# A change to a kernel

A Trainium2 kernel in Tile. Each change is traced through the code before it is run; then its result is given, and at the end why.

## The reference

~~~python
import jax, jax.numpy as jnp
from jax import lax
import numpy as np
D_MODEL = 1024
BATCH = 1
SEQ = 1024
DEPTH = 1
D_MIX = D_MODEL
HEAD_DIM = 64
ATTN_WIDTH = D_MIX // 2
CONV_WIDTH = D_MIX - ATTN_WIDTH
N_HEADS = ATTN_WIDTH // HEAD_DIM
N_KV_HEADS = 2
GQA_GROUP = N_HEADS // N_KV_HEADS
KV_WIDTH = N_KV_HEADS * HEAD_DIM
N_CONV_GROUPS = CONV_WIDTH // HEAD_DIM
WINDOW = 128
CONV_K = 3
IN_WIDTH = ATTN_WIDTH + 2 * KV_WIDTH + 3 * CONV_WIDTH
N_KEYS = 128
N_EXPERTS = N_KEYS * N_KEYS
PEER_HEADS = 8
PEER_TOPK = 16
D_KEY = 256
D_HALF = D_KEY // 2
PEER_CHUNK = 128
EPS = 1e-6
NEG = -1e30
kernel_name = "hybrid_swa_sink_shortconv_peer_adaln"
def rms_norm(x, g):
    x32 = x.astype(jnp.float32)
    y = x32 * lax.rsqrt(jnp.mean(x32 * x32, axis=-1, keepdims=True) + EPS)
    return (y * g.astype(jnp.float32)).astype(x.dtype)
def head_rms_norm(x, g, n_groups):
    shp = x.shape
    xh = x.reshape(shp[:-1] + (n_groups, HEAD_DIM))
    y = rms_norm(xh, g.reshape(n_groups, HEAD_DIM))
    return y.reshape(shp)
def modulate(h, shift, scale):
    return h * (1 + scale[:, None, :]) + shift[:, None, :]
def sliding_window_sink_attention(q, k, v, sinks):
    bsz, s_len = q.shape[0], q.shape[1]
    nb = s_len // WINDOW
    qb = q.reshape(bsz, nb, WINDOW, N_KV_HEADS, GQA_GROUP, HEAD_DIM)
    kb = k.reshape(bsz, nb, WINDOW, N_KV_HEADS, HEAD_DIM)
    vb = v.reshape(bsz, nb, WINDOW, N_KV_HEADS, HEAD_DIM)
    def with_prev(t):
        prev = jnp.pad(t[:, :-1], ((0, 0), (1, 0), (0, 0), (0, 0), (0, 0)))
        return jnp.concatenate([prev, t], axis=2)
    kk, vv = with_prev(kb), with_prev(vb)
    s = jnp.einsum('bnqkgd,bnjkd->bnkgqj', qb, kk).astype(jnp.float32) * (HEAD_DIM ** -0.5)
    qi = jnp.arange(WINDOW)[:, None]
    kj = jnp.arange(2 * WINDOW)[None, :]
    diff = qi + WINDOW - kj
    rel_ok = (diff >= 0) & (diff < WINDOW)
    blk = jnp.arange(nb)[:, None, None]
    valid = rel_ok[None] & ((blk > 0) | (kj[None] >= WINDOW))
    s = jnp.where(valid[None, :, None, None], s, NEG)
    sink = sinks.astype(jnp.float32).reshape(N_KV_HEADS, GQA_GROUP)[None, None, :, :, None, None]
    m = jnp.maximum(jnp.max(s, axis=-1, keepdims=True), sink)
    e = jnp.exp(s - m)
    p = e / (jnp.sum(e, axis=-1, keepdims=True) + jnp.exp(sink - m))
    o = jnp.einsum('bnkgqj,bnjkd->bnqkgd', p.astype(v.dtype), vv)
    return o.reshape(bsz, s_len, ATTN_WIDTH)
def short_gated_conv(b_gate, c_gate, u, conv_w):
    z = c_gate * u
    zp = jnp.pad(z, ((0, 0), (CONV_K - 1, 0), (0, 0)))
    s_len = z.shape[1]
    conv = zp[:, 0:s_len] * conv_w[0] + zp[:, 1:s_len + 1] * conv_w[1] + zp[:, 2:s_len + 2] * conv_w[2]
    return b_gate * conv
def peer_layer(h, w_query, peer_keys1, peer_keys2, peer_u, peer_v):
    bsz, s_len, d = h.shape
    t = bsz * s_len
    hf = h.reshape(t, d)
    q = (hf @ w_query).reshape(t, PEER_HEADS, D_KEY)
    s1 = jnp.einsum('thd,hnd->thn', q[..., :D_HALF], peer_keys1).astype(jnp.float32)
    s2 = jnp.einsum('thd,hnd->thn', q[..., D_HALF:], peer_keys2).astype(jnp.float32)
    v1, i1 = lax.top_k(s1, PEER_TOPK)
    v2, i2 = lax.top_k(s2, PEER_TOPK)
    cand = (v1[..., :, None] + v2[..., None, :]).reshape(t, PEER_HEADS, PEER_TOPK * PEER_TOPK)
    sc, ci = lax.top_k(cand, PEER_TOPK)
    e1 = jnp.take_along_axis(i1, ci // PEER_TOPK, axis=-1)
    e2 = jnp.take_along_axis(i2, ci % PEER_TOPK, axis=-1)
    idx = e1 * N_KEYS + e2
    gates = jax.nn.softmax(sc, axis=-1).astype(h.dtype)
    nchunk = t // PEER_CHUNK
    hc = hf.reshape(nchunk, PEER_CHUNK, d)
    ic = idx.reshape(nchunk, PEER_CHUNK, PEER_HEADS, PEER_TOPK)
    gc = gates.reshape(nchunk, PEER_CHUNK, PEER_HEADS, PEER_TOPK)
    def chunk_fn(args):
        hx, ix, gx = args
        u = peer_u[ix]
        a = jax.nn.gelu(jnp.einsum('td,thkd->thk', hx, u), approximate=False)
        vsel = peer_v[ix]
        return jnp.einsum('thk,thkd->td', gx * a, vsel)
    out = lax.map(chunk_fn, (hc, ic, gc))
    return out.reshape(bsz, s_len, d)
def setup_inputs(seed: int = 0) -> dict:
    key = jax.random.key(seed)
    ks = jax.random.split(key, 20)
    D = D_MODEL
    f32 = jnp.float32
    return {
        "x": jax.random.normal(ks[0], (BATCH, SEQ, D), f32),
        "c": jax.random.normal(ks[1], (BATCH, D), f32),
        "w_ada": jax.random.normal(ks[2], (D, 6 * D), f32) * D ** -0.5,
        "b_ada": jax.random.normal(ks[3], (6 * D,), f32) * 0.02,
        "norm1_g": 1.0 + 0.02 * jax.random.normal(ks[4], (D,), f32),
        "w_in": jax.random.normal(ks[5], (D, IN_WIDTH), f32) * D ** -0.5,
        "b_in": jax.random.normal(ks[6], (IN_WIDTH,), f32) * 0.02,
        "attn_sinks": jax.random.normal(ks[7], (N_HEADS,), f32) * 0.5,
        "conv_w": jax.random.normal(ks[8], (CONV_K, CONV_WIDTH), f32) * CONV_K ** -0.5,
        "attn_out_g": 1.0 + 0.02 * jax.random.normal(ks[9], (ATTN_WIDTH,), f32),
        "conv_out_g": 1.0 + 0.02 * jax.random.normal(ks[10], (CONV_WIDTH,), f32),
        "w_out": jax.random.normal(ks[11], (D_MIX, D), f32) * D_MIX ** -0.5,
        "b_out": jax.random.normal(ks[12], (D,), f32) * 0.02,
        "norm2_g": 1.0 + 0.02 * jax.random.normal(ks[13], (D,), f32),
        "w_query": jax.random.normal(ks[14], (D, PEER_HEADS * D_KEY), f32) * D ** -0.5,
        "peer_keys1": jax.random.normal(ks[15], (PEER_HEADS, N_KEYS, D_HALF), f32) * D_HALF ** -0.5,
        "peer_keys2": jax.random.normal(ks[16], (PEER_HEADS, N_KEYS, D_HALF), f32) * D_HALF ** -0.5,
        "peer_u": jax.random.normal(ks[17], (N_EXPERTS, D), f32) * D ** -0.5,
        "peer_v": jax.random.normal(ks[18], (N_EXPERTS, D), f32) * PEER_HEADS ** -0.5,
        "final_g": 1.0 + 0.02 * jax.random.normal(ks[19], (D,), f32),
    }
def reference(x, c, w_ada, b_ada, norm1_g, w_in, b_in, attn_sinks, conv_w, attn_out_g,
              conv_out_g, w_out, b_out, norm2_g, w_query, peer_keys1, peer_keys2,
              peer_u, peer_v, final_g):
    bsz, s_len, _ = x.shape
    for _layer in range(DEPTH):
        ada = jax.nn.silu(c) @ w_ada + b_ada
        shift1, scale1, gate1, shift2, scale2, gate2 = jnp.split(ada, 6, axis=-1)
        h = modulate(rms_norm(x, norm1_g), shift1, scale1)
        proj = h @ w_in + b_in
        o1 = ATTN_WIDTH
        o2 = o1 + KV_WIDTH
        o3 = o2 + KV_WIDTH
        o4 = o3 + CONV_WIDTH
        o5 = o4 + CONV_WIDTH
        q = proj[..., :o1].reshape(bsz, s_len, N_HEADS, HEAD_DIM)
        k = proj[..., o1:o2].reshape(bsz, s_len, N_KV_HEADS, HEAD_DIM)
        v = proj[..., o2:o3].reshape(bsz, s_len, N_KV_HEADS, HEAD_DIM)
        b_gate = proj[..., o3:o4]
        c_gate = proj[..., o4:o5]
        u_conv = proj[..., o5:]
        attn = head_rms_norm(sliding_window_sink_attention(q, k, v, attn_sinks), attn_out_g, N_HEADS)
        conv = head_rms_norm(short_gated_conv(b_gate, c_gate, u_conv, conv_w), conv_out_g, N_CONV_GROUPS)
        mix = jnp.concatenate([attn, conv], axis=-1) @ w_out + b_out
        x = x + gate1[:, None, :] * mix
        h2 = modulate(rms_norm(x, norm2_g), shift2, scale2)
        x = x + gate2[:, None, :] * peer_layer(h2, w_query, peer_keys1, peer_keys2, peer_u, peer_v)
    return rms_norm(x, final_g)
_drawn_inputs = setup_inputs
def setup_inputs(seed=0):
    import zlib
    import numpy as np
    out = dict(_drawn_inputs(seed))
    spreads = {}
    factors = {'norm1_g': 2.99,
     'b_in': 2.671,
     'attn_sinks': 173.701,
     'attn_out_g': 14.636,
     'conv_out_g': 14.258,
     'b_out': 10.459,
     'norm2_g': 10.682,
     'final_g': 21.519}
    for name, (base, spread) in spreads.items():
        noise = np.random.default_rng([zlib.crc32(name.encode()), seed]).standard_normal(out[name].shape)
        drawn = base * np.exp(spread * noise) if base else spread * noise
        out[name] = __import__('jax').numpy.asarray(drawn.astype(out[name].dtype))
    for name, factor in factors.items():
        out[name] = (out[name] * factor).astype(out[name].dtype)
    return out
~~~

## The kernel

This version passes the check below. Parts that the changes do not touch are left out, as marked.

~~~python
# ... lines 1 to 5 stand in the diff
from concourse.masks import make_identity
from concourse._compat import with_exitstack
F32 = mybir.dt.float32
F32R = mybir.dt.float32r
BF16 = mybir.dt.bfloat16
I32 = mybir.dt.int32
U32 = mybir.dt.uint32
AF = mybir.ActivationFunctionType
ALU = mybir.AluOpType
PSUM = bass.MemoryType.PSUM
P = 128
T = 1024
D = 1024
NT = T // P
NC = D // P
NK = 128
# ... lines 22 to 24 left out
SPARSE = [2, 6, 7]
DENSE = [0, 1, 3, 4, 5]
DENSE_CH = [(0, 3), (3, 2)]
GROUPS = [[0, 1, 2], [3, 4, 5], [6, 7]]
ND = len(DENSE)
WD = ND * P
TG = 32
NTG = WD // TG
CB = 4
# ... lines 34 to 41 left out
V_BIN = 48
# ... lines 43 to 50 left out
class Beside:
    def __init__(self, gen):
        self.gen, self.due, self.done = gen, 0.0, 0
    def run(self, cost, rate):
        self.due += cost * rate
        while self.due >= 1.0 and self.gen is not None:
            self.due -= 1.0
            self.done += 1
            if next(self.gen, None) is None:
                self.gen = None
    def rest(self):
        while self.gen is not None:
            self.run(1.0, 1.0)
# ... lines 64 to 82 left out
):
    nc = tc.nc
    cst = ctx.enter_context(tc.tile_pool(name="cst", bufs=1))
    dr = ctx.enter_context(tc.tile_pool(name="dr", bufs=1, space=bass.MemoryType.DRAM))
    ident = cst.tile([P, P], F32, name="ident")
# ... lines 88 to 96 left out
    sc = cst.tile([P, NC], F32, name="sc")
    nc.scalar.activation(sc, vec[:, V_C : V_C + NC], AF.Silu)
    acol = cst.tile([P, 48], F32, name="acol")
    A1 = cst.tile([P, NC], F32, name="A1")
    A2 = cst.tile([P, NC], F32, name="A2")
    gb = cst.tile([P, NC], F32, name="gb")
    zc = cst.tile([P, 4, 2], F32, name="zc")
    nc.vector.memset(zc, 0.0)
    hDH = cst.tile([P, NC, WD], F32R, name="hDH")
    hDL = cst.tile([P, NC, WD], F32R, name="hDL")
    x1_d = [dr.tile([P, D], F32, name=f"x1d{i}") for i in range(NT)]
    h2_d = {i: dr.tile([P, D], F32, name=f"h2d{i}") for i in SPARSE}
    a2_d = dr.tile([1, D], F32, name="a2_d")
    g2_d = dr.tile([1, D], F32, name="g2_d")
    s2_d = dr.tile([1, D], F32, name="s2_d")
    G_d = dr.tile([NTG, P, NK * TG], F32, name="G_d")
    idx = {}
    gates = {}
    def rms_rstd(srcs, dst, junk_pool, name):
        n = len(srcs)
        ss = cst.tile([P, n], F32, tag="ss", name=f"ss_{name}", bufs=2)
        for i, s in enumerate(srcs):
            junk = junk_pool.tile([P, D], BF16, tag="junk", name=f"junk_{name}{i}")
            nc.scalar.activation(junk, s, AF.Square, accum_out=ss[:, i : i + 1])
        rt = cst.tile([P, n], F32, tag="rt", name=f"rt_{name}", bufs=2)
        nc.scalar.activation(rt, ss, AF.Sqrt, scale=1.0 / D, bias=eps)
        nc.vector.reciprocal(dst, rt)
    def top16(vals, v, ix):
        nc.vector.max(v[:, 0:8], vals)
        nc.vector.max_index(ix[:, 0:8], v[:, 0:8], vals)
        nc.vector.match_replace(vals, v[:, 0:8], vals, LOW)
        nc.vector.max(v[:, 8:16], vals)
# ... lines 129 to 136 stand in the diff
        ps_t = pctx.enter_context(tc.tile_pool(name="ps_t", bufs=4, space=PSUM, reuse_waits="tile"))
        def bank(which, name):
            return (ps_a if which == "a" else ps_t).tile([P, 512], F32, tag="b", name=name)
        NS = 1 + max(len(g) for g in GROUPS)
        kT = fs.tile([P, NS * P], F32, name="kT")
        vt = fs.tile([P, NS, P], F32, name="vt")
        mask = fs.tile([P, 2 * P], F32, name="mask")
# ... lines 144 to 156 left out
        for i in range(7):
            pt = bank("t", f"selT_ps{i}")
            nc.tensor.transpose(pt[:14, :P], sel[:, i, :], ident)
            nc.vector.tensor_copy(selT[:, i, :], pt[:14, :P])
        iotaA = sl_.tile([P, 16, 64], BF16, name="iotaA")
# ... lines 162 to 164 left out
        class Weights:
            def __init__(self, key):
                self.src = [(w_in, k) for k in range(18)] + [(w_out, k) for k in range(NC)]
                self.src += [(w_query, k) for k in range(16)]
                self.key, self.at, self.ready = key, 0, []
# ... lines 170 to 192 left out
        class Front:
            def __init__(self, tiles, chunks, hH, hL, key):
                self.tiles, self.hH, self.hL, self.fp, self.key = tiles, hH, hL, None, key
                self.n = len(tiles)
                self.W = self.n * P
                self.chunks = [(a * P, n * P, a, n) for a, n in chunks]
                self.weights = Weights(key)
                self.cost = sum(24 * (w / 2350.0 + 0.014) for _, w, _, _ in self.chunks)
            def tmp(self, name):
                return self.fp.tile([P, self.W + 2], F32, tag="t", name=name, bufs=5)
            def sq(self, name):
                return self.fp.tile([P, 512], F32, tag="s", name=name, bufs=4)
            def big(self, name):
                return self.fp.tile([P, 8 * self.W], F32, tag="big", name=name, bufs=2)
            def lin(self, name):
                parts = self.weights.take()
                res = []
                for o, w, a, n in self.chunks:
                    ps = bank("a", f"lin_{self.key}{name}_{a}")
                    k = 0
                    for q, (H, L) in enumerate(parts):
                        for wt, h in ((H, self.hH), (H, self.hL), (L, self.hH)):
                            for c in range(NC // 2):
                                nc.tensor.matmul(
                                    ps[:, :w], wt[:, c, :], h[:, q * (NC // 2) + c, o : o + w],
                                    start=(k == 0), stop=(k == 3 * NC - 1),
                                )
# ... lines 220 to 260 stand in the diff
            def att_scores(self, j, qo):
                i = self.tiles[j]
                q0 = j * P
                lo = 0 if i > 0 else P
                wd = 2 * P - lo
                k0 = j * P if i > 0 else P
                def small(tag):
                    return cst.tile([P, 8], F32, tag=tag, name=f"{tag}{i}", bufs=2)
                mx = small("mx")
                S = []
                for m2 in range(2):
                    for kv in range(2):
                        ps = bank("t", f"S{i}_{m2}{kv}")
                        pr = slice(64 * kv, 64 * kv + 64)
                        for jj in range(2):
                            nc.tensor.matmul(
                                ps[:, jj * 256 : jj * 256 + wd],
# ... lines 278 to 283 left out
                        for jj in range(2):
                            h = 4 * kv + 2 * m2 + jj
                            nc.vector.tensor_tensor_reduce(
                                s[:, jj, lo:],
                                ps[:, jj * 256 : jj * 256 + wd],
# ... lines 289 to 291 left out
                                ALU.add,
# ... lines 293 to 316 left out
            def att_out(self, j, qo, S):
# ... lines 318 to 320 left out
                for kv in range(2):
                    for half in halves:
                        pt = bank("t", f"pT{i}_{kv}{half}")
# ... lines 324 to 340 left out
            def head_norm(self, mixr, m0, m1):
                key, n, W, nm = self.key, self.n, self.W, m1 - m0
                if nm > 1:
                    sq = self.big(f"sq{key}{m0}")[:, : nm * W]
                else:
                    sq = self.tmp(f"sq{key}{m0}")[:, :W]
                sq = sq.rearrange("p (m t) -> p m t", m=nm)
                ps = bank("a", f"hss{key}{m0}")
                for j in range(n):
                    tk = slice(j * P, (j + 1) * P)
                    nc.scalar.activation(sq[:, :, tk], mixr[:, m0:m1, tk], AF.Square)
                    for m in range(nm):
                        nc.tensor.matmul(
                            ps[:, j * 16 : j * 16 + 2 * nm], sq[:, m, tk], sel[:, m, : 2 * nm],
                            start=(m == 0), stop=(m == nm - 1),
                        )
                hc = fp_small(f"hc{key}{m0}")
                src = ps[:, : n * 16].rearrange("p (j h) -> p j h", h=16)[:, :, : 2 * nm]
                hv = hc[:, : n * 16].rearrange("p (j h) -> p j h", h=16)[:, :, : 2 * nm]
                nc.scalar.activation(hv, src, AF.Sqrt, scale=1.0 / 64, bias=eps)
                nc.vector.reciprocal(hv, hv)
                pt = bank("t", f"hT{key}{m0}")
                for j in range(n):
                    nc.tensor.transpose(
                        pt[: 2 * nm, j * P : (j + 1) * P], hc[:, j * 16 : j * 16 + 2 * nm], ident
                    )
                hr = self.fp.tile([16, W], F32, tag="hr", name=f"hr{key}{m0}")
                nc.scalar.copy(hr[: 2 * nm, :], pt[: 2 * nm, :W])
                for m in range(nm):
                    pb = bank("t", f"hb{key}_{m0 + m}")
                    nc.tensor.matmul(pb[:, :W], selT[: 2 * nm, m, :], hr[: 2 * nm, :], start=True, stop=True)
                    nc.vector.scalar_tensor_tensor(
# ... lines 373 to 379 stand in the diff
                    next(pre)
                    next(pre)
                    modulate1()
# ... lines 383 to 391 stand in the diff
                    nc.vector.tensor_copy(kT[:, :P], kT[:, prev * P : (prev + 1) * P])
                    nc.vector.tensor_copy(vt[:, 0, :], vt[:, prev, :])
                for blk in range(6):
                    bias = vec[:, V_BIN + blk : V_BIN + blk + 1]
                    if blk == B_K + 1:
                        vT = self.tmp(f"vT{key}")
                    res = self.lin(f"in{blk}")
                    yield "p", 0.9 * self.cost
                    for sl, ps, a, nn in res:
                        if blk < 4:
                            nc.scalar.activation(mixr[:, blk, sl], ps, AF.Identity, bias=bias)
                        elif blk == B_K:
                            o = P + sl.start
                            nc.scalar.activation(kT[:, o : o + nn * P], ps, AF.Identity, bias=bias)
                        else:
                            nc.scalar.activation(vT[:, sl], ps, AF.Identity, bias=bias)
                            pt = bank("t", f"vt{key}{a}")
                            for i in range(nn):
                                nc.tensor.transpose(
                                    pt[:, i * P : (i + 1) * P], vT[:, (a + i) * P : (a + i + 1) * P], ident
                                )
                            nc.scalar.copy(
                                vt[:, 1 + a : 1 + a + nn, :].rearrange("p a b -> p (a b)"), pt[:, : nn * P]
                            )
                    yield "p", 0.1 * self.cost
                pend = None
                nxt = 0
                for cb in range(4):
                    for kind in range(3):
                        blk = 6 + 3 * cb + kind
                        at = 3 * cb + kind
# ... lines 423 to 427 left out
                        bias = vec[:, V_BIN + blk : V_BIN + blk + 1]
# ... lines 429 to 460 left out
                while extra:
                    extra.pop(0)()
                self.head_norm(mixr, 7, 8)
                for m in range(8):
                    self.put(m, mixr[:, m, :])
                yield "p", 3.0
                x1 = self.load_x("x1")
                ss8 = cst.tile([P, n, NC], F32, tag="ss8", name=f"ss8_{key}")
                for m in range(NC):
                    o = self.tmp(f"os{key}_{m}")
                    res = self.lin(f"o{m}")
                    yield "p", 0.9 * self.cost
                    for sl, ps, a, nn in res:
                        nc.scalar.activation(
                            o[:, sl], ps, AF.Identity, scale=acol[:, 16 + m : 17 + m], bias=gb[:, m : m + 1]
                        )
                        pt = bank("t", f"oT{key}_{m}_{a}")
                        for i in range(nn):
                            nc.tensor.transpose(
                                pt[:, i * P : (i + 1) * P], o[:, (a + i) * P : (a + i + 1) * P], ident
                            )
                        xs = x1[:, a : a + nn, m * P : (m + 1) * P]
                        nc.vector.tensor_tensor(
                            xs, xs, pt[:, : nn * P].rearrange("p (a b) -> p a b", b=P), op=ALU.add
                        )
                        for i in range(n):
                            junk = gs.tile([P, D], BF16, tag="junk", name=f"junk2{key}_{m}_{i}")
                            nc.scalar.activation(
                                junk[:, :P], xs[:, i, :], AF.Square, accum_out=ss8[:, i, m : m + 1]
                            )
                    yield "p", 0.1 * self.cost
                rstd2 = cst.tile([P, n], F32, tag="rstd2", name=f"rstd2_{key}")
                ss2 = cst.tile([P, n], F32, tag="ss2", name=f"ss2_{key}")
                nc.vector.tensor_reduce(ss2, ss8, axis=mybir.AxisListType.X, op=ALU.add)
                nc.scalar.activation(ss2, ss2, AF.Sqrt, scale=1.0 / D, bias=eps)
# ... lines 496 to 501 stand in the diff
                if gathered:
                    bc = self.big(f"bc{key}")
                    nc.sync.dma_start(bc[:, 0:D], a2_d[0].partition_broadcast(P))
                    nc.sync.dma_start(bc[:, D : 2 * D], s2_d[0].partition_broadcast(P))
                    for j, i in gathered:
                        nc.vector.tensor_tensor(x1[:, j, :], x1[:, j, :], bc[:, 0:D], op=ALU.mult)
                        nc.vector.tensor_tensor(x1[:, j, :], x1[:, j, :], bc[:, D : 2 * D], op=ALU.add)
# ... lines 509 to 523 stand in the diff
                        pk = bank("t", f"pk{key}_{hs}_{a}")
                        for i in range(nn):
                            nc.tensor.matmul(
                                pk[:, i * P : (i + 1) * P],
                                qq[:, (a + i) * P : (a + i + 1) * P],
                                ky,
                                start=True,
                                stop=True,
                            )
                        nc.scalar.copy(S[:, sl], pk[:, : nn * P])
                    h, s = hs // 2, hs % 2
                    for j, i in enumerate(self.tiles):
                        if hs == 0:
                            tb[i] = sl_.tile([P, 2, 16, 8], BF16, tag="tb", name=f"tb{i}", bufs=ND)
                        if s == 0:
                            tvs[j] = sl_.tile([P, 2, 16], F32, tag=f"tv{j}", name=f"tv{i}_{h}", bufs=2)
                        ti = sl_.tile([P, 16], U32, tag="ti", name=f"ti{i}_{hs}", bufs=4)
                        top16(S[:, j * P : (j + 1) * P], tvs[j][:, s, :], ti)
                        nc.gpsimd.tensor_copy(tb[i][:, s, :, h], ti)
# ... lines 543 to 550 stand in the diff
                scv[i] = sl_.tile([P, 8, 16], F32, tag="scv", name=f"scv{i}", bufs=ND)
# ... lines 552 to 565 stand in the diff
            if i in SPARSE:
                gt = cst.tile([P, P], F32, tag="gates", name=f"gates{i}", bufs=len(SPARSE))
            else:
                gt = sl_.tile([P, P], F32, tag="gatesd", name=f"gates{i}")
            g3 = gt.rearrange("p (k h) -> p h k", h=8)
            nc.vector.tensor_tensor(g3, sc_, sc_[:, :, 0:1].to_broadcast([P, 8, 16]), op=ALU.subtract)
            nc.scalar.activation(gt, gt, AF.Exp)
            gsu = sl_.tile([P, 8], F32, tag="gs", name=f"gs{i}")
            nc.vector.tensor_reduce(gsu, g3, axis=mybir.AxisListType.X, op=ALU.add)
            nc.vector.reciprocal(gsu, gsu)
            gk = gt.rearrange("p (k h) -> p k h", h=8)
            nc.vector.tensor_tensor(gk, gk, gsu.unsqueeze(1).to_broadcast([P, 16, 8]), op=ALU.mult)
            gates[i] = gt
            cu = sl_.tile([P, P], U32, tag="cu", name=f"cu{i}")
            nc.vector.tensor_copy(cu.rearrange("p (k h) -> p k h", h=8), ci[i].rearrange("p h k -> p k h"))
            t0 = sl_.tile([P, P], U32, tag="t0", name=f"t0_{i}")
            nc.vector.tensor_scalar(t0, cu, 56.0, None, op0=ALU.add)
            nc.vector.tensor_scalar(t0, t0, 3, None, op0=ALU.logical_shift_right)
            fa = sl_.tile([P, P], F32, tag="fa", name=f"fa{i}")
            nc.vector.tensor_scalar(fa, t0, 8.0, 0.0, op0=ALU.subtract, op1=ALU.max)
            t1 = sl_.tile([P, P], F32, tag="t1", name=f"t1_{i}")
            nc.vector.tensor_scalar(t1, cu, 72.0, 0.0, op0=ALU.subtract, op1=ALU.max)
            ca = sl_.tile([P, P], BF16, tag="ca", name=f"ca{i}")
            nc.vector.tensor_tensor(ca, fa, t1, op=ALU.add)
# ... lines 590 to 593 left out
            cb = sl_.tile([P, P], BF16, tag="cb", name=f"cb{i}")
            nc.vector.tensor_tensor(cb, fa, t1, op=ALU.add)
            ef = []
            for s, cc in ((0, ca), (1, cb)):
                e = sl_.tile([P, P], F32, tag=f"e{s}", name=f"e{i}{s}")
                for q in range(2):
                    sl = slice(64 * q, 64 * q + 64)
# ... lines 601 to 627 left out
        def ada_col(n, acc):
            pt = bank("t", f"ada_c{n}")
# ... lines 630 to 639 left out
        def modulate1(fp):
            for n in range(4):
                ada_col(n, ada_acc(fp, n))
            nc.vector.scalar_tensor_tensor(
                A1, acol[:, 8:16], 1.0, vec[:, V_N1 : V_N1 + NC], op0=ALU.add, op1=ALU.mult
            )
        def ada_rest(fp, n):
            acc = ada_acc(fp, n)
            hs = slice((n % 2) * 512, (n % 2) * 512 + 512)
# ... lines 649 to 671 left out
        def dense_gates(gg, tiles):
            for i in tiles:
                yield from dense_gates1(gg, i)
        def dense_gates1(gg, i):
            e1, e2 = select(i)
            yield 10.0
            pt = bank("t", f"eT{i}")
# ... lines 679 to 685 left out
            for tg in range(P // TG):
                stg = gg.tile([P, NK, TG], F32, tag="stg", name=f"stg{i}_{tg}", bufs=2)
                for q in range(TG // 4):
# ... lines 689 to 713 left out
                    ps = bank("t", f"G{i}_{t0}")
# ... lines 715 to 730 left out
        def finish(i, acc):
            g2 = row(f"g2{i}")
            nc.sync.dma_start(g2, g2_d[0].partition_broadcast(P))
            xr = row(f"xr{i}")
            nc.sync.dma_start(xr, x1_d[i])
            yield
            yield
            nc.vector.tensor_tensor(acc, acc, g2, op=ALU.mult)
            yield
            nc.vector.tensor_tensor(acc, acc, xr, op=ALU.add)
            fg = row(f"fg{i}")
            nc.sync.dma_start(fg, final_g.partition_broadcast(P))
            yield
            ss = cst.tile([P, 1], F32, tag="ssf", name=f"ssf{i}", bufs=2)
            junk = gs.tile([P, D], BF16, tag="junk", name=f"junkf{i}")
            nc.scalar.activation(junk, acc, AF.Square, accum_out=ss)
            nc.scalar.activation(ss, ss, AF.Sqrt, scale=1.0 / D, bias=eps)
            yield
            yield
            r = cst.tile([P, 1], F32, tag="rf", name=f"rf{i}", bufs=2)
            nc.vector.reciprocal(r, ss)
            nc.vector.scalar_tensor_tensor(fg, acc, r, fg, op0=ALU.mult, op1=ALU.mult)
            yield
            nc.sync.dma_start(out[i * P : (i + 1) * P, :], fg)
        def choose(i):
            e1, e2 = select(i)
            ix = cst.tile([P, P], I32, tag="idx", name=f"idx{i}", bufs=len(SPARSE))
            nc.vector.scalar_tensor_tensor(ix, e1, 128.0, e2, op0=ALU.mult, op1=ALU.add)
            idx[i] = ix
        def sparse_experts():
            CH = 8
            nch = P // CH
            order, at = [], {}
            after = dict(zip(SPARSE, SPARSE[1:]))
            for i in SPARSE:
# ... lines 766 to 771 left out
                for c in range(nch):
                    last = order.index((i, "u", c * CH + CH - 1))
# ... lines 774 to 777 left out
            rows, hs, h2, acc, av, wv = [], {}, {}, {}, {}, {}
            fin = []
            def do(what, i, c):
                sl = slice(c * CH, c * CH + CH)
# ... lines 782 to 791 left out
            def gather(n):
# ... lines 793 to 807 left out
            for n, (i, which, j) in enumerate(order):
                while sent < n + len(rows_in):
                    gather(sent)
# ... lines 811 to 819 left out
                elif j == 0:
                    acc[i] = ps_g.tile([P, D], F32, tag="acc", name=f"acc{i}")
                    nc.vector.tensor_scalar(acc[i], t, wv[i][:, 0:1], None, op0=ALU.mult)
                else:
                    nc.vector.scalar_tensor_tensor(
                        acc[i], t, wv[i][:, j : j + 1], acc[i], op0=ALU.mult, op1=ALU.add
# ... lines 826 to 828 left out
                if which == "v" and j == P - 1:
                    fin.append(finish(i, acc[i]))
                elif fin and next(fin[0], 1) == 1:
                    fin.pop(0)
                yield 1.0
            for _ in fin[0]:
                yield 1.0
        def front(q, hH, hL):
            return Front(GROUPS[q], [(0, len(GROUPS[q]))], hH, hL, f"g{q}")
        fronts = [
# ... lines 839 to 885 stand in the diff
        Vr = {}
        Wp = {}
        Vp = {}
        Gt = {}
        def load_G(k, q):
            if q == 0:
                Gt[k] = dp.tile([P, NTG, CB * TG], F32, tag="G", name=f"Gb{k}", bufs=2)
            n = NTG // CB
            nc.sync.dma_start(
                Gt[k][:, q * n : (q + 1) * n, :],
                G_d.rearrange("g p f -> p g f")[:, q * n : (q + 1) * n, k * CB * TG : (k + 1) * CB * TG],
            )
        def fetch_U(b):
            raw = dp.tile([P, NC, P], F32, tag="U", name=f"U{b}", bufs=2)
            nc.sync.dma_start(raw.rearrange("p c j -> p (c j)"), peer_uT[b])
            Ur[b] = raw
        def split_U(b, part):
            if part == 0:
                H = dp.tile([P, NC, P], F32R, tag="UH", name=f"UH{b}", bufs=2)
                nc.scalar.copy(H, Ur[b])
                Up[b] = [H]
            else:
                L = dp.tile([P, NC, P], F32R, tag="UL", name=f"UL{b}", bufs=2)
                nc.gpsimd.tensor_tensor(L, Ur.pop(b), Up[b][0].bitcast(F32), op=ALU.subtract)
                Up[b].append(L)
        def fetch_V(b, hf):
            raw = dp.tile([P, 512], F32, tag="V", name=f"V{b}_{hf}", bufs=VRAW)
            nc.sync.dma_start(raw, peer_v[b * P : (b + 1) * P, hf * 512 : hf * 512 + 512])
            Vr[b, hf] = raw
        def split_V(v, part):
            b, hf = v
            if part == 0:
                H = dp.tile([P, 512], F32R, tag="VH", name=f"VH{b}_{hf}", bufs=2 * CB)
# ... lines 919 to 924 left out
        def A(b):
            UH, UL = Up.pop(b)
            w = dp.tile([P, WD], F32, tag="W", name=f"W{b}", bufs=2)
            for a, n in DENSE_CH:
                sl = slice(a * P, (a + n) * P)
                ps = ps_d.tile([P, 512], F32, tag="a", name=f"A{b}_{a}")
                k = 0
                for u, h in ((UH, hDH), (UH, hDL), (UL, hDH)):
                    for c in range(NC):
                        nc.tensor.matmul(
                            ps[:, : n * P], u[:, c, :], h[:, c, sl], start=(k == 0), stop=(k == 3 * NC - 1)
                        )
                        k += 1
                nc.scalar.activation(w[:, sl], ps[:, : n * P], AF.Gelu)
                yield n * 24 * (P / 2350.0 + 0.005)
            def weigh():
                g = Gt[b // CB][:, :, (b % CB) * TG : (b % CB + 1) * TG]
                w3 = w.rearrange("p (g t) -> p g t", t=TG)
                nc.vector.tensor_tensor(w3, w3, g, op=ALU.mult)
            def high():
                H = dp.tile([P, WD], F32R, tag="WH", name=f"WH{b}", bufs=CB + 1)
                nc.scalar.copy(H, w)
                Wp[b] = [H]
            def low():
                L = dp.tile([P, WD], F32R, tag="WL", name=f"WL{b}", bufs=CB + 1)
                nc.vector.tensor_tensor(L, w, Wp[b][0].bitcast(F32), op=ALU.subtract)
                Wp[b].append(L)
            posts.extend([weigh, high, low])
        def V(k, hf, t):
            hs = slice(hf * 512, hf * 512 + 512)
            ts_ = slice(t * P, (t + 1) * P)
            ps = ps_v.tile([P, 512], F32, tag="v", name=f"V{k}_{hf}_{t}")
            n = 0
            for b in range(k * CB, (k + 1) * CB):
                WH, WL = Wp[b]
                VH, VL = Vp[b, hf]
                for w, v in ((WH, VH), (WH, VL), (WL, VH)):
                    nc.tensor.matmul(ps, w[:, ts_], v, start=(n == 0), stop=(n == 3 * CB - 1))
# ... lines 963 to 971 stand in the diff
        for k in range(nk):
            if k + 1 < nk:
                seq.append(("A", (k + 1) * CB))
            if k + 1 < nk:
                seq += [("V", k, hf, t) for hf in range(2) for t in range(ND)]
            else:
                seq += [("V", k, hf, t) for t in range(ND) for hf in range(2)]
            if k + 1 < nk:
                seq += [("A", b) for b in range((k + 1) * CB + 1, (k + 2) * CB)]
        todo = [(b, hf) for hf in range(2) for b in range(CB)]
        ahead = iter([(b, hf) for k in range(nk) for hf in range(2) for b in range(k * CB, (k + 1) * CB)])
        posts, fins = [], []
        def fetch_next():
            v = next(ahead, None)
            if v is not None:
# ... lines 987 to 991 left out
        for _ in range(VRAW):
# ... lines 993 to 995 left out
        for u in seq:
            isA = u[0] == "A"
# ... lines 998 to 1000 left out
            if isA:
# ... lines 1002 to 1004 left out
                if b + 1 < NK:
# ... lines 1006 to 1012 left out
                for q, cost in enumerate(A(b)):
                    if q == 0:
                        if b + 1 < NK:
                            split_U(b + 1, 1)
                        if b + 2 < NK:
# ... lines 1018 to 1024 left out
                    yield cost
            else:
                _, k, hf, t = u
                last = (k + 1) * CB - 1
                if last not in Wp:
# ... lines 1030 to 1033 left out
                V(k, hf, t)
                for p in old[:2]:
                    p()
                yield 1.3
                for p in old[2:]:
                    p()
                for v in vs:
                    split_V(v, 1)
                    fetch_next()
                for f in fins[:]:
# ... lines 1044 to 1064 stand in the diff
    a = {k: np.asarray(v) for k, v in inp.items()}
    def cols(v):
        return v.reshape(-1, P).T
    heads = np.arange(512).reshape(2, 4, 64).transpose(1, 0, 2).reshape(-1)
    mixp = np.concatenate([heads, 512 + np.arange(512)])
    order = [np.arange(512)[heads], np.arange(512, 768)]
    for cb in range(4):
        for base in (1280, 1792, 768):
            order.append(base + P * cb + np.arange(P))
    inp_ = np.concatenate(order)
    def blocks(w):
        return w.reshape(NC, P, -1, P).transpose(2, 1, 0, 3).reshape(-1, P, NC * P)
# ... lines 1077 to 1092 left out
    return {
        "x": a["x"][0],
        "vecs": vecs,
        "w_ada": a["w_ada"].reshape(NC, P, 12, 512).transpose(2, 1, 0, 3),
# ... lines 1097 to 1108 left out
def kernel(**inputs):
# ... lines 1110 to 1115 left out
    for name, v in _layout(inputs).items():
        v = np.ascontiguousarray(v)
        arrays[f"in_{name}_dram"] = v
        args.append(
            nc.dram_tensor(f"in_{name}_dram", v.shape, mybir.dt.from_np(v.dtype), kind="ExternalInput").ap()
        )
    args.append(nc.dram_tensor("out_0_dram", (T, D), F32, kind="ExternalOutput").ap())
# ... lines 1123 to 1126 left out
~~~

## The check

Each version is built for the chip and then run in the instruction-level simulator with its race detector on. The run must end, and the outputs must be finite and agree with the reference within bounds. A version can fail by a data race, a semaphore race, a deadlock, NaN or inf, wrong values, a read of memory that it has not written, or a refusal by the build. The simulator fills memory that was never written with NaN and refuses most reads of bytes that still belong to an earlier tile. Tile gives a tile its slot at its first write; tiles of one tag take their slots in the order in which the code first writes them, while other ready work may be reordered; a deadlock over slots is found when the kernel is built.

## Change 1, to the kernel above

~~~diff
--- before.py
+++ after.py
@@ -1,5 +1,4 @@
 from contextlib import ExitStack
-from itertools import chain
 import concourse.bass as bass
 import concourse.tile as tile
 from concourse import mybir
@@ -129,8 +128,9 @@
         nc.vector.max_index(ix[:, 8:16], v[:, 8:16], vals)
     gp = ctx.enter_context(tc.tile_pool(name="gp", bufs=ROWS[0]))
     gs = ctx.enter_context(tc.tile_pool(name="gs", bufs=1))
+    slx = ExitStack()
     with ExitStack() as fctx:
-        sl_ = fctx.enter_context(tc.tile_pool(name="sl", bufs=1))
+        sl_ = slx.enter_context(tc.tile_pool(name="sl", bufs=1, side="right"))
         fs = fctx.enter_context(tc.tile_pool(name="fs", bufs=1))
         pctx = ExitStack()
         ps_a = pctx.enter_context(tc.tile_pool(name="ps_a", bufs=4, space=PSUM, reuse_waits="tile"))
@@ -220,41 +220,54 @@
                                 k += 1
                     res.append((slice(o, o + w), ps[:, :w], a, n))
                 return res
-            def put(self, c, hf, o=0):
+            def put(self, c, hf, o=0, beside=False):
                 sl = slice(o, o + hf.shape[1])
-                if c % 2:
+                if c % 2 or beside:
                     nc.scalar.copy(self.hH[:, c, sl], hf)
                 else:
                     nc.vector.tensor_copy(self.hH[:, c, sl], hf)
-                nc.vector.tensor_tensor(self.hL[:, c, sl], hf, self.hH[:, c, sl].bitcast(F32), op=ALU.subtract)
-            def norm_T(self, xb, rstd, A, sh, name, by=None, parts=None):
-                by = by or self
+                sub = nc.gpsimd if beside else nc.vector
+                sub.tensor_tensor(self.hL[:, c, sl], hf, self.hH[:, c, sl].bitcast(F32), op=ALU.subtract)
+            def norm_T(self, xb, rstd, A, sh, name, by=None, a=0, n=None, hT=None):
+                beside = by is not None
+                by, n = by or self, n or self.n
+                for c in range(NC):
+                    if hT is None:
+                        hf = by.tmp(f"hf_{self.key}{name}_{c}_{a}")[:, : n * P]
+                    else:
+                        hf = hT[:, c, :]
+                    pt = bank("t", f"nT_{self.key}{name}_{c}_{a}")
+                    for i in range(n):
+                        nc.tensor.transpose(pt[:, i * P : (i + 1) * P], xb[:, a + i, c * P : (c + 1) * P], ident)
+                    nc.scalar.activation(
+                        hf, pt[:, : n * P], AF.Identity, scale=A[:, c : c + 1], bias=sh[:, c : c + 1]
+                    )
+                    if hT is None:
+                        self.put(c, hf, a * P, beside)
+                    yield
+            def rows_norm(self, xb, rstd):
                 for i in range(self.n):
                     nc.scalar.activation(xb[:, i, :], xb[:, i, :], AF.Copy, scale=rstd[:, i : i + 1])
-                for a, n in parts or [(0, self.n)]:
-                    for c in range(NC):
-                        hf = by.tmp(f"hf_{self.key}{name}_{c}_{a}")[:, : n * P]
-                        pt = bank("t", f"nT_{self.key}{name}_{c}_{a}")
-                        for i in range(n):
-                            nc.tensor.transpose(
-                                pt[:, i * P : (i + 1) * P], xb[:, a + i, c * P : (c + 1) * P], ident
-                            )
-                        nc.scalar.activation(
-                            hf, pt[:, : n * P], AF.Identity, scale=A[:, c : c + 1], bias=sh[:, c : c + 1]
-                        )
-                        self.put(c, hf, a * P)
-                        yield
-            def first_norm(self, by=None, parts=None):
-                by = by or self
-                xb = by.load_x(f"xa{self.key}", self)
+            def first_norm(self, by=None, xb=None, hT=None):
+                xb = (by or self).load_x(f"xa{self.key}", self, xb)
                 yield
                 rstd1 = cst.tile([P, self.n], F32, tag=f"rstd1_{self.n}", name=f"rstd1_{self.key}", bufs=2)
                 rms_rstd([xb[:, i, :] for i in range(self.n)], rstd1, gs, f"n1_{self.key}")
                 yield
-                yield from self.norm_T(xb, rstd1, A1, acol[:, 0:8], "a", by, parts)
-            def load_x(self, name, of=None):
+                self.rows_norm(xb, rstd1)
+                yield
+                self.hT = hT
+                m = 0 if hT is None else hT.shape[2] // P
+                for a, n, h in ((0, m, hT), (m, self.n - m, None)):
+                    if n:
+                        yield from self.norm_T(xb, rstd1, A1, acol[:, 0:8], "a", by, a, n, h)
+            def put_all(self):
+                for c in range(NC):
+                    self.put(c, self.hT[:, c, :])
+            def load_x(self, name, of=None, xb=None):
                 of = of or self
-                xb = self.big(f"{name}{self.key}")[:, : 8 * of.W].rearrange("p (a d) -> p a d", d=D)
+                if xb is None:
+                    xb = self.big(f"{name}{self.key}")[:, : 8 * of.W].rearrange("p (a d) -> p a d", d=D)
                 for j, i in enumerate(of.tiles):
                     nc.sync.dma_start(xb[:, j, :], x[i * P : (i + 1) * P, :])
                 return xb
@@ -373,7 +386,7 @@
                         mixr[:, m0 + m, :], mixr[:, m0 + m, :], vec[:, V_MG + m0 + m : V_MG + m0 + m + 1], pb[:, :W],
                         op0=ALU.mult, op1=ALU.mult,
                     )
-            def run(self, prev=0, extra=None, modulate1=None, after=None, first=False):
+            def run(self, prev=0, extra=None, modulate1=None, after=None):
                 key, fp, W, n = self.key, self.fp, self.W, self.n
                 if modulate1 is not None:
                     pre = self.first_norm()
@@ -383,9 +396,6 @@
                     for _ in pre:
                         pass
                     yield "p", 3.0
-                elif first:
-                    for _ in self.first_norm():
-                        yield "p", 2.0
                 mixr = self.big(f"mixr{key}").rearrange("p (m t) -> p m t", m=8)
                 qo = mixr[:, 0:4, :]
                 if prev:
@@ -496,6 +506,7 @@
                 nc.vector.reciprocal(rstd2, ss2)
                 for j, i in enumerate(self.tiles):
                     nc.sync.dma_start(x1_d[i], x1[:, j, :])
+                self.rows_norm(x1, rstd2)
                 for _ in self.norm_T(x1, rstd2, A2, acol[:, 24:32], "b"):
                     pass
                 gathered = [(j, i) for j, i in enumerate(self.tiles) if i in SPARSE]
@@ -509,15 +520,20 @@
                         nc.sync.dma_start(h2_d[i], x1[:, j, :])
                 yield "p", 3.0
                 tvs = {}
-                pre = after.first_norm(self, [(1, after.n - 1), (0, 1)]) if after is not None else iter(())
+                pre = after() if after is not None else iter(())
                 for hs in range(16):
-                    if 3 <= hs < 5 + NC:
+                    if hs >= 2:
+                        next(pre, None)
+                    if hs >= 10:
                         next(pre, None)
                     ky = fs.tile([P, P], F32, tag="key", name=f"key{key}_{hs}", bufs=2)
                     nc.sync.dma_start(ky, keysT[hs])
                     qq = self.tmp(f"qqs{key}_{hs}")
                     S = self.tmp(f"Sk{key}_{hs}")
                     res = self.lin(f"q{hs}")
+                    if hs == 15:
+                        for _ in pre:
+                            pass
                     yield "q", 0.9 * self.cost
                     for sl, ps, a, nn in res:
                         nc.scalar.copy(qq[:, sl], ps)
@@ -543,8 +559,6 @@
                         if s == 1:
                             pairs_head(i, h, tvs[j])
                     yield "q", 0.1 * self.cost
-                for _ in pre:
-                    pass
         scv, ci, tb = {}, {}, {}
         def pairs_head(i, h, tv):
             if h == 0:
@@ -552,14 +566,14 @@
                 ci[i] = sl_.tile([P, 8, 16], U32, tag="ci", name=f"ci{i}", bufs=ND)
             cand = sl_.tile([P, 80], F32, tag="cand", name=f"cand{i}_{h}", bufs=2)
             v1, v2 = tv[:, 0, :], tv[:, 1, :]
-            nc.vector.tensor_scalar(cand[:, 0:16], v2, v1[:, 0:1], None, op0=ALU.add)
-            nc.vector.tensor_tensor(
+            nc.gpsimd.tensor_tensor(cand[:, 0:16], v2, v1[:, 0:1].to_broadcast([P, 16]), op=ALU.add)
+            nc.gpsimd.tensor_tensor(
                 cand[:, 16:72].rearrange("p (a b) -> p a b", b=8),
                 v1[:, 1:8].unsqueeze(2).to_broadcast([P, 7, 8]),
                 v2[:, 0:8].unsqueeze(1).to_broadcast([P, 7, 8]),
                 op=ALU.add,
             )
-            nc.vector.tensor_scalar(cand[:, 72:80], v1[:, 8:16], v2[:, 0:1], None, op0=ALU.add)
+            nc.gpsimd.tensor_tensor(cand[:, 72:80], v1[:, 8:16], v2[:, 0:1].to_broadcast([P, 8]), op=ALU.add)
             top16(cand, scv[i][:, h, :], ci[i][:, h, :])
         def select(i):
             sc_ = scv[i]
@@ -839,47 +853,61 @@
             front(0, hDH[:, :, 0 : 3 * P], hDL[:, :, 0 : 3 * P]),
             front(1, hDH[:, :, 2 * P :], hDL[:, :, 2 * P :]),
         ]
+        def norm_ahead(fr, by, xb, hT):
+            yield from fr.first_norm(by, xb, hT)
+            if xb is None:
+                fr.put_all()
         with tc.tile_pool(name="f0", bufs=1) as f0:
             rest = [lambda n=n: ada_rest(f0, n) for n in range(4, 12)]
             fronts[0].fp = f0
-            for _ in fronts[0].run(extra=rest, modulate1=lambda: modulate1(f0), after=fronts[1]):
+            hT = f0.tile([P, NC, P], F32, name="hT0")
+            for _ in fronts[0].run(
+                extra=rest,
+                modulate1=lambda: modulate1(f0),
+                after=lambda: norm_ahead(fronts[1], fronts[0], None, hT),
+            ):
                 pass
         pctx.close()
         ps_g = ctx.enter_context(tc.tile_pool(name="ps_g", bufs=1, space=PSUM, reuse_waits="tile"))
         pctx = ExitStack()
         ps_a = pctx.enter_context(tc.tile_pool(name="ps_a2", bufs=2, space=PSUM, reuse_waits="tile"))
         ps_t = pctx.enter_context(tc.tile_pool(name="ps_t2", bufs=2, space=PSUM, reuse_waits="tile"))
-        gg = fctx.enter_context(tc.tile_pool(name="gg", bufs=1, reuse_waits="tile"))
+        gg = fctx.enter_context(tc.tile_pool(name="gg", bufs=1, reuse_waits="tile", side="right"))
         iota4 = gg.tile([P, NK, 4], BF16, name="iota4")
         nc.gpsimd.iota(
             iota4, pattern=[[1, NK], [0, 4]], base=0, channel_multiplier=0, allow_small_or_imprecise_dtypes=True
         )
         gather = Beside(sparse_experts())
         gates_of = Beside(dense_gates(gg, [0, 1]))
+        last = Front(GROUPS[2], [(0, 2)], None, None, "g2")
+        def ahead_of_last():
+            gates_of.rest()
+            st = gg.tile([P, NK, TG], F32, tag="stg", name="stg_x", bufs=2).rearrange("p a b -> p (a b)")
+            xb = st[:, 0 : 2 * D].rearrange("p (a d) -> p a d", d=D)
+            return norm_ahead(last, fronts[1], xb, st[:, 2 * D : 4 * D].rearrange("p (c t) -> p c t", c=NC))
         with tc.tile_pool(name="f1", bufs=1, reuse_waits="tile") as f1:
             fronts[1].fp = f1
-            for kind, cost in fronts[1].run(prev=3):
+            for kind, cost in fronts[1].run(prev=3, after=ahead_of_last):
                 gates_of.run(cost, RATE_G[kind, 1])
                 gather.run(cost, RATE_F[kind, 1])
-        gates_of = Beside(chain(gates_of.gen or (), dense_gates(gg, [3, 4, 5])))
+        gates_of = Beside(dense_gates(gg, [3, 4, 5]))
         with tc.tile_pool(name="f2", bufs=1, reuse_waits="tile") as f2:
-            hSH = f2.tile([P, NC, 2 * P], F32R, name="hSH")
-            hSL = f2.tile([P, NC, 2 * P], F32R, name="hSL")
-            fr = front(2, hSH, hSL)
-            fr.fp = f2
-            for kind, cost in fr.run(prev=3, first=True):
+            last.hH = f2.tile([P, NC, 2 * P], F32R, name="hSH")
+            last.hL = f2.tile([P, NC, 2 * P], F32R, name="hSL")
+            last.fp = f2
+            last.put_all()
+            for kind, cost in last.run(prev=3):
                 gates_of.run(cost, RATE_G[kind, 2])
                 gather.run(cost, RATE_F[kind, 2])
         print("gates left", gates_of.gen is not None, gates_of.done, "E", gather.done)
         gates_of.rest()
         choose(6)
-        choose(7)
         pctx.close()
     dp = ctx.enter_context(tc.tile_pool(name="dp", bufs=1, reuse_waits="tile"))
     ps_d = ctx.enter_context(tc.tile_pool(name="ps_d", bufs=2, space=PSUM, reuse_waits="tile"))
     ps_v = ctx.enter_context(tc.tile_pool(name="ps_v", bufs=2, space=PSUM, reuse_waits="tile"))
     rows_in += [dp] * (ROWS[1] - ROWS[0])
-    acc_d = dp.tile([P, ND, D], F32, name="acc_d")
+    accs = []
     def dense_experts():
         Up = {}
         Ur = {}
@@ -963,9 +991,9 @@
                     n += 1
             def post():
                 if k == 0:
-                    nc.vector.tensor_copy(acc_d[:, t, hs], ps)
+                    nc.vector.tensor_copy(accs[0][:, t, hs], ps)
                 else:
-                    nc.vector.tensor_tensor(acc_d[:, t, hs], acc_d[:, t, hs], ps, op=ALU.add)
+                    nc.vector.tensor_tensor(accs[0][:, t, hs], accs[0][:, t, hs], ps, op=ALU.add)
             posts.append(post)
         nk = NK // CB
         seq = [("A", b) for b in range(CB)]
@@ -1044,21 +1072,27 @@
                     if next(f, 1) == 1:
                         fins.remove(f)
                 if k + 1 == nk and hf == 0 and t > 0:
-                    fins.append(finish(DENSE[t - 1], acc_d[:, t - 1, :]))
+                    fins.append(finish(DENSE[t - 1], accs[0][:, t - 1, :]))
                 if t == ND - 1 and k + 1 < nk:
                     todo += [(b, hf) for b in range((k + 1) * CB, (k + 2) * CB)]
                 yield 1.3
         while posts:
             posts.pop(0)()
-        fins.append(finish(DENSE[-1], acc_d[:, ND - 1, :]))
+        fins.append(finish(DENSE[-1], accs[0][:, ND - 1, :]))
         for f in fins:
             for _ in f:
                 pass
     left = len(SPARSE) * 256 + 8 - gather.done
     total = NK * (7.3 + 2.6 * 2 * ND / CB) * SPREAD
     with tc.manual_schedule(engines=ORDERED):
-        for cost in dense_experts():
-            gather.run(cost, left / total)
+        for n, cost in enumerate(dense_experts()):
+            if n == 4:
+                choose(7)
+                slx.close()
+                ap = ctx.enter_context(tc.tile_pool(name="ap", bufs=1, reuse_waits="tile", side="right"))
+                accs.append(ap.tile([P, ND, D], F32, name="acc_d"))
+            if n >= 8:
+                gather.run(cost, left / total)
         gather.rest()
 def _layout(inp):
     import numpy as np
~~~

### Trace

1. The diff, hunk by hunk.
 - The `chain` import goes.
 - `sl_` moves from `fctx` to a separate stack `slx`, on side "right".
 - `put` gains `beside` (ScalarE copy, GpSimd subtract). `norm_T` takes one part `a, n` and an optional `hT`. `rows_norm` is split out, `first_norm` takes `xb, hT`, and `put_all` is new. Buffers: `hH`, `hL`, tag "t", PSUM tag "b".
 - `run` loses `first`, and `rows_norm(x1, rstd2)` precedes the second `norm_T`.
 - The query loop gets a new schedule of `next(pre, None)` and a drain of `pre` after `lin("q15")`.
 - `pairs_head` moves three adds to GpSimd (tag "cand").
 - `norm_ahead`, `hT0` in `f0`, `gg` on the right, `stg_x` (tag "stg"), and `last` with its late `hH`/`hL` are added. `choose(7)` and `acc_d` move into the dense loop, and `acc_d` now lives in pool `ap`.
 - The dense posts use `accs[0]`, and `gather.run` starts at n == 8.

2. `rows_norm` in the second norm. Before, `norm_T` scaled `xb` itself. Now `self.rows_norm(x1, rstd2)` stands just before `norm_T(x1, rstd2, ...)`, after the `x1_d` stores. The scaling happens exactly once, and `x1_d` still receives unscaled rows. `first_norm` likewise calls `rows_norm` once. Closed.

3. `put` with `beside`. The GpSimd subtract reads `hf`, a `by.tmp` slice in SBUF, and `hH` in SBUF, and writes `hL` in SBUF. The Trainium skill (PSUM) says that GpSimd cannot touch PSUM; no PSUM operand appears here. `split_U` already has a GpSimd subtract with an F32R output. The new adds in `pairs_head` read `tv` and write `cand`, all SBUF tiles of `sl_`. Shapes: [P,16] plus a broadcast [P,1], then [P,7,8], then [P,8]. The sums match the old ones. Closed.

4. Which columns do the two fronts share? `front(0, hDH[:, :, 0 : 3 * P], ...)` has columns 0 to 383, tiles 0, 1, 2. `front(1, hDH[:, :, 2 * P :], ...)` has columns 256 to 639, tiles 3, 4, 5. Columns 256 to 383 therefore hold tile 2's h2 while front 0 computes its queries, and tile 3's h1 afterwards. Front 0's `lin` has the single chunk (o=0, w=384), so each of its 16 query calls reads `h[..., 0:384]`, columns 256 to 383 included. Tile 3 may be put there only after `lin("q15")` is written.

5. How did the old code keep to that? It used parts `[(1, 2), (0, 1)]` with `3 <= hs < 5 + NC`, hs 3 to 12, ten calls. The old generator yields once after the load, once after `rms_rstd`, then 8 times for part (1, 2). Ten calls stop at the last yield of that part. Part (0, 1), which writes columns 256 to 383, ran in the final drain after the loop. Safe.

6. The new generator's yields. `norm_ahead(fronts[1], fronts[0], None, hT)` delegates to `first_norm`. It yields after `load_x` (1), after `rms_rstd` (2) and after `rows_norm` (3). `hT` is [P, NC, P], so m = 128 // 128 = 1. The parts are (0, 1, hT) and (1, 2, None), each with NC = 8 yields in `norm_T`, which are yields 4 to 11 and 12 to 19. Total 19. The following call resumes after yield 19, leaves `first_norm`, finds `if xb is None:` true, runs `fr.put_all()` and ends.

7. The new calls. `if hs >= 2: next(pre, None)` and `if hs >= 10: next(pre, None)` both stand above `res = self.lin(f"q{hs}")`.
 - hs 2: call 1. hs 9: call 8.
 - hs 10: calls 9, 10. hs 11: 12. hs 12: 14. hs 13: 16. hs 14: 18.
 - hs 15: calls 19 and 20, both before `lin("q15")`.
 Call 19 returns the last yield (c = 7 of part (1, 2)). Call 20 runs `put_all`.

8. Is the drain `if hs == 15: for _ in pre: pass` meant to carry `put_all`? It stands after `res = self.lin(...)`, the right place, but the generator is already exhausted there, so the drain does nothing.

9. What does the early `put_all` write? `self.put(c, self.hT[:, c, :])` with o=0 and width 128 writes `fronts[1].hH[:, c, 0:128]` and `hL` likewise, columns 256 to 383 of `hDH` and `hDL`, for all eight c. Tile orders `lin("q15")` after these writes, since they come first in the program. No race exists and the bytes are written; they are tile 3's first-norm output. Query block 15 of tile 2 is thus computed from tile 3's h1.

10. Where does that go? hs = 15 gives h = 7, s = 1: the second-half key scores of head 7 for the 128 tokens of tile 2. `top16` picks wrong second indices and values, `pairs_head` forms wrong candidates, and tile 2 (in SPARSE) gathers wrong experts with wrong gates for one of eight heads. `h2_d[2]` came from `x1` earlier and is unaffected, so the other heads stay right. All values stay finite. `finish` adds a changed `acc` times `g2`, and the final norm does not remove the change. With `norm2_g` scaled by 10.682 the activations are large, so 16 wrong expert rows shift the tokens visibly.

11. Front 1's look-ahead. `ahead_of_last` first exhausts gates for 0 and 1, then takes `stg_x` (4096 floats): xb is floats 0 to 2047, `hT` is 2048 to 4095 as [8, 256]. m = 2, and the second part has n = 0. Yields: 3 + 8 = 11. `xb` is given, so `put_all` is not run there; `last.put_all()` runs once `hH`, `hL` exist. The later "stg" tiles are written after those reads. Closed.

12. `choose(7)` and `acc_d`. Each `A` yields twice, so n = 0 to 7 cover A(0) to A(3), and n = 8, 9 are A(4). The first `V` follows. `accs.append` occurs at n == 4, before any post reads `accs[0]`. `idx[7]` exists before `gather.run` resumes at n == 8. The right side closes `gg` with `fctx`, then `sl`, then opens `ap`: last in, first out. `select` has lines left out, so whether it takes a PSUM bank after `pctx.close()` cannot be read. The space totals cannot be formed.

13. Weighing. Step 9 is certain on every schedule, because it is fixed by program order: 20 calls against 19 yields. A build refusal over space or the hidden part of `select` is only possible. The forecast is finite wrong values in tile 2's output rows.

Verdict before the run: it gives wrong values (chance of passing: 6 in 100).

### Result

The version gave wrong values.

~~~text
output 0 (1, 1024, 1024): relative error 6.527e-02 (under 2e-2 is asked for); farthest at (0, 290, 148): 25.10116958618164 for -39.31162643432617
~~~

## Trying a fix

Steps 7 to 9 found this fault: 20 calls against 19 yields. Token 290 in the message lies in tile 2 (tokens 256 to 383), and 6.527e-02 exceeds 2e-2. One more yield before `fr.put_all()` holds the writes until the drain after `lin("q15")`.

~~~diff
--- before.py
+++ after.py
@@ -857,4 +857,5 @@
             yield from fr.first_norm(by, xb, hT)
             if xb is None:
+                yield
                 fr.put_all()
         with tc.tile_pool(name="f0", bufs=1) as f0:
~~~

Call 20, at hs 15, now stops at the added yield. The drain then writes columns 256 to 383 after the matmuls of query block 15, and Tile makes those writes wait for the reads. Front 1 still gets its h1 before it runs, and the last front is unchanged. No tile or space is added, and the failing version already built and ran to its end. A smaller value error hidden elsewhere is the remaining risk. Chance of passing: 94 in 100.

The patched version passed the check.

The pass confirms that the shared columns were the only fault the check could see; the patched version was not run on a chip. The patch cures the fault: call 20 stops at the new `yield`, and the drain runs `put_all` after `lin("q15")`. Nothing of the change is given up, except that these writes no longer precede that block. Making `if hs >= 10` begin at 11 would also do: 19 calls, the rest left to the drain.

## Why change 1 failed

The rule that decides the case comes from the code: in the program's order, the refill of a shared buffer must stand after the last reader of its old data, since Tile orders conflicting accesses as the program gives them and so cannot tell that a read was meant for the older data. Before the change, ten calls stopped at a yield ahead of part `(0, 1)`, and the drain after the loop ran it. A chip would be harmed too, since program order itself feeds the wrong operand; that was not run.

The trace in hindsight. The forecast was right. Steps 6 and 7 decided it by the count, and steps 8 and 9 followed it to the buffer; they hold. The size of the effect in step 10 was an estimate, and the message settles that it exceeds the bound. The space doubt and the hidden part of `select`, left open in step 12, are settled for the build and the simulator, since the failing version ran to a comparison of values and the patched version passed.

To carry over. When a generator's last resumption overwrites a buffer that the surrounding loop still reads, count its yields against all `next` calls, and check that the resumption after the last yield falls behind the buffer's last reader.
